# A change to a kernel

A Trainium2 kernel in Tile. Each change is traced through the code before it is run; then its result is given, and at the end why.

## The inputs

From the reference program:

~~~python
D_MODEL = 1024
BATCH = 1
SEQ = 1024
DEPTH = 2
N_MIXERS = 2
N_ATTN_LAYERS = (DEPTH + 1) // 2
N_POOL_LAYERS = DEPTH // 2
N_HEADS = 8
HEAD_DIM = D_MODEL // (2 * N_HEADS)
V_DIM = 2 * HEAD_DIM
QK_WIDTH = 2 * N_HEADS * HEAD_DIM
ROT_DIM = HEAD_DIM // 4
ROPE_THETA = 500000.0
Q_BLOCK = 128
SUBLN_EPS = 1e-5
POOL_WINDOWS = (2, 4, 8, 16)
N_POOL_GROUPS = len(POOL_WINDOWS)
POOL_GROUP_DIM = D_MODEL // N_POOL_GROUPS
N_GROUPS = 4
EXPERTS_PER_GROUP = 8
N_EXPERTS = N_GROUPS * EXPERTS_PER_GROUP
TOP_K = 2
D_EXPERT = D_MODEL // 2
MOE_BLOCK = 128
ROUTER_BIAS_SCALE = 0.01
DEEPNORM_ALPHA = (2 * DEPTH) ** 0.25
DEEPNORM_BETA = (8 * DEPTH) ** -0.25
LN_EPS = 1e-5
CHUNK = 64
EPS = 1e-6
ROPE_THETA_2 = 10000.0
RET_HEADS = 4
RET_HEAD_DIM = 64
RET_WIDTH = RET_HEADS * RET_HEAD_DIM
MLA_HEADS = 8
MLA_NOPE = 64
MLA_ROPE = 32
MLA_V = 64
MLA_WIDTH = MLA_HEADS * MLA_V
MLA_Q_RANK = 256
MLA_KV_RANK = 128
GLA_HEADS = 4
GLA_DK = 32
GLA_DV = 64
GLA_KWIDTH = GLA_HEADS * GLA_DK
def setup_inputs(seed=0):
    out = dict(first_inputs(seed))
    for name, value in second_inputs(seed + 1).items():
        if name != "x":
            out[name + "_2"] = value
    return out
def setup_inputs(seed=0):
    import zlib
    import numpy as np
    out = dict(_drawn_inputs(seed))
    spreads = {}
    factors = {'attn_lk1': 3.566,
     'attn_lq2': 4.2,
     'attn_sub_g': 4.379,
     'pool_scale': 6.112,
     'moe_b_grp_router': 6.973,
     'moe_b_exp_router': 5.045,
     'norm_w_2': 6.9,
     'ada_b_2': 2.87,
     'mla_q_norm_2': 8.0,
     'w_uq_2': 2.723,
     'mla_kv_norm_2': 8.0,
     'gla_b_g2_2': 8.0,
     'gla_norm_2': 8.0,
     'final_norm_2': 2.874}
    for name, (base, spread) in spreads.items():
        noise = np.random.default_rng([zlib.crc32(name.encode()), seed]).standard_normal(out[name].shape)
        drawn = base * np.exp(spread * noise) if base else spread * noise
        out[name] = jnp.asarray(drawn.astype(out[name].dtype))
    for name, factor in factors.items():
        out[name] = (out[name] * factor).astype(out[name].dtype)
    return out
~~~

## The kernel

This version passes the check below. Parts that the changes do not touch are left out, as marked.

~~~python
import math
from contextlib import ExitStack
import numpy as np
import concourse.bass as bass
import concourse.tile as tile
from concourse import mybir
from concourse.bass import ds
F32 = mybir.dt.float32
F32R = mybir.dt.float32r
BF16 = mybir.dt.bfloat16
I32 = mybir.dt.int32
AF = mybir.ActivationFunctionType
ALU = mybir.AluOpType
AX = mybir.AxisListType
PSUM = bass.MemoryType.PSUM
S = 1024
D = 1024
P = 128
NT = S // P
KD = D // P
NH = 8
# ... lines 22 to 53 left out
    same = ch[:, None] == ch[None, :]
# ... lines 55 to 57 left out
class Ctx:
# ... lines 59 to 61 left out
    def name(self, s):
        self.n += 1
        return f"{s}_{self.n}"
    def split(self, src, hi, lo, hi_eng="act"):
        nc = self.nc
        if hi_eng == "act":
            nc.scalar.activation(hi, src, AF.Copy)
        elif hi_eng == "dve":
            nc.vector.tensor_copy(hi, src)
        else:
            nc.gpsimd.tensor_copy(hi, src)
        (nc.gpsimd if hi_eng == "pool" else nc.vector).tensor_tensor(lo, src, hi.bitcast(F32), op=ALU.subtract)
# ... lines 74 to 78 left out
    def transpose_split(self, src, hi, lo, ps, scale=None):
        nc = self.nc
        for g in range(2):
            tp = ps.tile([P, 4, P], F32, tag="tp", name=self.name("tp"))
# ... lines 83 to 85 left out
    def load_raw(self, view, pool, tag):
        raw = pool.tile([P, 2048], F32, tag=tag, name=self.name("wraw"))
        a, b = view.shape[1:]
        raw = raw.rearrange("p (a b) -> p a b", b=b)
        self.nc.sync.dma_start(raw, view)
        return raw
    def split_w(self, raw, pool, tag, lo_eng=None):
        a, b = raw.shape[1:]
        w = pool.tile([P, 2, a, b], F32R, tag=tag, name=self.name("wcut"))
        hi, lo = w[:, 0], w[:, 1]
        self.nc.scalar.activation(hi, raw, AF.Copy)
        (lo_eng or self.nc.vector).tensor_tensor(lo, raw, hi.bitcast(F32), op=ALU.subtract)
# ... lines 98 to 102 left out
class Weights:
    def __init__(self, g, slots, cut):
        self.g, self.cut = g, cut
        self.use(slots)
    def use(self, slots, turn=0):
        self.slots, self.turn = slots, turn
    def load(self, view):
        raw = self.g.load_raw(view, *self.slots[self.turn % len(self.slots)])
        self.turn += 1
        return raw
    def split(self, raw, lo_eng=None):
        return self.g.split_w(raw, *self.cut, lo_eng)
def phase_qkv(g, x_in, v_sb, fill):
# ... lines 116 to 118 left out
    with tc.tile_pool(name="p1", bufs=1) as p1, tc.tile_pool(name="p1w", bufs=2) as pw, \
         tc.tile_pool(name="p1ps", bufs=2, space=PSUM) as ps:
# ... lines 121 to 131 left out
        for b in range(4):
            for wi, dst in ((0, qd), (1, kd)):
                c0 = wi * D + b * 256
                raw, first = piece(c0) if first is None else first, None
# ... lines 136 to 175 left out
            raw = piece(c0)
# ... lines 177 to 184 left out
class Attention:
# ... lines 186 to 212 left out
    def spare(self):
# ... lines 214 to 216 left out
    def load(self, h):
        g, nc, a = self.g, self.g.nc, self.g.a
        qk = self.qk[h] = []
        for m in range(2):
            r = 2 * h + m
            q, kh, kl = (self.pk[h % 2].tile([P, S], F32R, tag=f"{n}{m}", name=g.name(n)) for n in ("q", "kh", "kl"))
            nc.sync.dma_start(q.bitcast(F32), a["qd"][r].rearrange("s d t -> (s d) t"))
            for half in range(2):
                nc.sync.dma_start(kh[64 * half:64 * half + 64].bitcast(F32), a["kd"][r, 0])
                nc.sync.dma_start(kl[64 * half:64 * half + 64].bitcast(F32), a["kd"][r, 1])
            qk.append((q, kh, kl))
    def tile(self):
        return self.PS.tile([P, S], F32, tag="S", name=self.g.name("S"))
    def scores(self, h, i):
        g, nc, B = self.g, self.g.nc, self.g.nc.vector
# ... lines 232 to 263 left out
        B.scalar_tensor_tensor(f, sm[0], self.nlam, f, op0=ALU.mult, op1=ALU.mult)
# ... lines 265 to 314 left out
    def turn_out(self, h):
        nc, o = self.g.nc, self.oraw.pop(h)
        tp = self.tile()
# ... lines 318 to 320 left out
    def run(self, oT, fill):
        g, tc = self.g, self.g.tc
        self.oT = oT
        with tc.tile_pool(name="p2k", bufs=1) as pk, tc.tile_pool(name="p2c", bufs=1) as pc, tc.tile_pool(name="p2p", bufs=2) as self.pp, \
             tc.tile_pool(name="p2ps", bufs=4, space=PSUM) as self.PS:
            self.pk.append(pk)
            self.lambdas(pc)
            self.last = pc.tile([P, NT], F32, name="osq_last")
            st = {}
            order = (("long", 0, 0), ("long", 1, 1), ("short", 2, 2), ("short", 0, 0), ("long", 2, 1), ("short", 1, 1))
            for n in range(4 * NH + 2):
                for kind, step, lag in order:
                    u = n - lag
                    if not 0 <= u < 4 * NH:
                        continue
                    h, k = divmod(u, 4)
                    i = k if kind == "short" else 7 - k
                    if step == 0:
                        if kind == "long" and k == 0:
                            if h + 1 < NH:
                                self.load(h + 1)
                            self.oraw[h] = self.pp.tile([P, NT, P], F32, tag="oraw", name=g.name("oraw"))
                            self.s0[h] = self.pp.tile([P, NT], F32, tag="s0", name=g.name("s0"), bufs=3)
                            fill(h)
                        st[kind, u] = self.scores(h, i)
                    elif step == 1:
                        st[kind, u] = self.turn(st[kind, u], i)
                    else:
                        self.out(st.pop((kind, u)), h, i)
                        if kind == "short" and k == 3:
                            self.norm(h)
                if n % 4 == 3 and n >= 7:
                    self.turn_out(n // 4 - 1)
            self.turn_out(NH - 1)
ALPHA = 4.0 ** 0.25
def layer_norm(g, pool, z, dst, gb, eps=1e-5):
# ... lines 357 to 369 left out
def spread_norm(g, pool, z, gb, eps=1e-5):
# ... lines 371 to 384 left out
def load_gb(g, pool, tag, layer, n):
    gb = pool.tile([P, 2, D], F32, tag=tag, name=g.name("gb"))
    for j, a in enumerate((g.a["ln_g"], g.a["ln_b"])):
        g.nc.sync.dma_start(gb[:, j], a[layer, n:n + 1].broadcast_to([P, D]))
    return gb
class Moe:
    def __init__(self, g, layer, wp, pool, h, hd, yd):
        self.g, self.l, self.wp, self.rt, self.h, self.hd, self.yd = g, layer, wp, pool, h, hd, yd
# ... lines 393 to 400 left out
        wg, wu, wd = (a[n][layer] for n in ("moe_w_gate", "moe_w_up", "moe_w_down"))
        rows = lambda w, kb: w[kb * 512:kb * 512 + 512].rearrange("(k p) c -> p k c", p=P)
        cols = lambda w, n: w[:, n * 512:n * 512 + 512].rearrange("(k p) c -> p k c", p=P)
        self.views, self.raws = [], []
# ... lines 405 to 410 left out
        for _ in range(n):
# ... lines 412 to 416 left out
    def turn(self, t, ps, pool):
# ... lines 418 to 420 left out
        for q in range(2):
            tp = ps.tile([P, 4, P], F32, tag="tp", name=g.name("tp"))
# ... lines 423 to 429 left out
        lp = ps.tile([P, 512], F32, tag="tp", name=g.name("lp"))
# ... lines 431 to 436 left out
    def temp(self, pool, lead, T, trail, n, dt=F32):
        lead, trail = tuple(lead), tuple(trail)
# ... lines 439 to 441 left out
        return x[:, 0:math.prod(shape)].rearrange(f"p ({' '.join(names)}) -> p {' '.join(names)}", **dict(zip(names, shape)))
# ... lines 443 to 453 left out
    def route(self, t0, t1, pool, ps):
        g, nc = self.g, self.g.nc
        T, B = t1 - t0, nc.vector
        ts = slice(t0, t1)
        lg = self.lg[:, ts]
        if t0 == 0:
# ... lines 460 to 463 left out
            self.idx = pool.tile([P, 2, 32], I32, name=g.name("idx"))
            self.sg = pool.tile([P, 32], F32, name=g.name("sg"))
            self.sums(ps, "tb", bufs=2)
# ... lines 467 to 490 left out
        if t1 == NT:
            self.slots()
# ... lines 493 to 496 left out
        B.tensor_reduce(gp, gx, axis=AX.X, op=ALU.add)
# ... lines 498 to 502 left out
        B.tensor_scalar(dp, dl, 1.0, None, op0=ALU.add)
# ... lines 504 to 507 left out
        if t1 == NT:
# ... lines 509 to 518 left out
            self.nround = pool.tile([P, 1], I32, name=g.name("nround"))
            B.tensor_copy(self.nround, rn)
    def sums(self, ps, tag, **kw):
        self.tb, self.tg = (ps.tile([P, n, 32], F32, tag=tag, name=self.g.name("tb"), **kw) for n in (2, 1))
    def windows(self, pool, t0, t1):
        g, B, T, ts = self.g, self.g.nc.vector, t1 - t0, slice(t0, t1)
# ... lines 525 to 532 left out
        self.sum(self.tb, A, Bm[:, :, :, 0:2], t0, t1)
# ... lines 534 to 543 left out
    def slots(self):
        self.g.nc.vector.tensor_scalar(self.idx, self.tb, 2.0 * S, None, op0=ALU.add)
    def slot_gates(self):
        self.g.nc.vector.tensor_copy(self.sg, self.tg[:, 0])
    def gather(self, xg, idx):
        self.g.nc.gpsimd.indirect_dma_start(out=xg, out_offset=None, in_=self.hd,
            in_offset=bass.IndirectOffsetOnAxis(ap=idx, axis=0), bounds_check=S - 1, oob_is_err=False)
    def x_t(self, xg, pool, ps):
        g = self.g
        xh = pool.tile([P, KD, P], F32R, tag="xgh", name=g.name("xgh"))
        xl = pool.tile([P, KD, P], F32R, tag="xgl", name=g.name("xgl"))
        g.transpose_split(xg.rearrange("p (k d) -> p k d", d=P), xh, xl, ps)
        return xh, xl
    def gate_up(self, wg, wu, x, pool, ps, lo_eng=None):
        g, nc = self.g, self.g.nc
        acc = [ps.tile([P, 512], F32, tag=f"acc{j}", name=g.name("gu")) for j in range(2)]
        for kb in range(2):
            for j, w in enumerate((wg, wu)):
                if w is None:
                    wh, wl = self.next_w(lo_eng)
                else:
                    wh, wl = self.wp.split(self.wp.load(w[kb * 512:kb * 512 + 512].rearrange("(k p) c -> p k c", p=P)))
                for k in range(4):
                    kk = 4 * kb + k
                    g.mm3(acc[j], x[0][:, kk], x[1][:, kk], wh[:, k], wl[:, k], kk == 0, kk == KD - 1)
# ... lines 569 to 572 left out
    def down(self, wd, sg, gate, yidx, pool, ps, no_dep):
# ... lines 574 to 576 left out
        tp = ps.tile([P, 4, P], F32, tag="tp", name=g.name("tp"))
        sv = sg.rearrange("p (k d) -> p k d", d=P)
        for k in range(4):
            nc.tensor.transpose(tp[:, k], sv[:, k], g.ident)
        g.split(tp, hh, hl)
        y = pool.tile([P, D], F32, tag="yo", name=g.name("yo"))
        for n in range(2):
            if wd is None:
                wh, wl = self.next_w()
            else:
                wh, wl = self.wp.split(self.wp.load(wd[:, n * 512:n * 512 + 512].rearrange("(k p) c -> p k c", p=P)))
            acc = ps.tile([P, 512], F32, tag="accy", name=g.name("accy"))
            for k in range(4):
                g.mm3(acc, hh[:, k], hl[:, k], wh[:, k], wl[:, k], k == 0, k == 3)
            if n == 0:
                nc.scalar.activation(y[:, 0:512], acc, AF.Copy, scale=gate)
            else:
                nc.vector.tensor_scalar(y[:, 512:1024], acc, gate, None, op0=ALU.mult)
        st = nc.gpsimd.indirect_dma_start(out=self.yd, out_offset=bass.IndirectOffsetOnAxis(ap=yidx, axis=0), in_=y, in_offset=None,
                                          bounds_check=2 * S - 1, oob_is_err=False)
        if no_dep is not None:
# ... lines 598 to 604 stand in the diff
        with tc.tile_pool(name=g.name("moex"), bufs=1, **near) as xp, tc.tile_pool(name=g.name("moe"), bufs=2, **near) as pool, \
             tc.tile_pool(name=g.name("moeps"), bufs=2, space=PSUM, **near) as ps:
            xgs = [xp.tile([P, D], F32, name=g.name("xg")) for _ in range(2)]
            for x in xgs:
                nc.gpsimd.memset(x, 0.0)
            no_dep = []
            self.gather(xgs[0], self.idx[:, 0, 0:1])
            self.gather(xgs[1], self.idx[:, 0, 1:2])
            pend = None
# ... lines 614 to 621 stand in the diff
                    x = self.x_t(xgs[(e + 1) % len(xgs)], pool, ps)
                if pend is not None:
                    pe, psg = pend
# ... lines 625 to 630 stand in the diff
                self.sums(ps, "tp")
                for t0 in (0, 4):
                    self.gates(self.windows(self.rt, t0, t0 + 4), t0, t0 + 4)
                self.slots()
                self.slot_gates()
                with tc.For_i(0, 32, 1) as e:
                    ic = pool.tile([P, 2, 1], I32, tag="ic", name=g.name("ic"))
                    nc.vector.tensor_copy(ic, self.idx[:, :, ds(e, 1)])
                    gc = pool.tile([P, 1], F32, tag="gc", name=g.name("gc"))
                    nc.vector.tensor_copy(gc, self.sg[:, ds(e, 1)])
                    self.gather(xgs[0], ic[:, 0])
                    x = self.x_t(xgs[0], pool, ps)
                    one = lambda w: w[ds(e, 1)].rearrange("o r c -> (o r) c")
                    sg = self.gate_up(one(wg), one(wu), x, pool, ps)
# ... lines 645 to 651 stand in the diff
        return z
def consts(g, pool, tmp):
    nc, a = g.nc, g.a
    g.ident = pool.tile([P, P], F32, name="ident")
    nc.sync.dma_start(g.ident, a["ident"])
    g.iota = pool.tile([P, P], F32, name="iota")
    nc.sync.dma_start(g.iota, a["iota"])
    tri = tmp.tile([P, P], F32, name="tri_f")
# ... lines 660 to 667 left out
    nc.vector.tensor_scalar(g.rounds, g.iota[:, 0:8], 128.0, 128.0, op0=ALU.mult, op1=ALU.add)
    g.tcode = pool.tile([P, 2, NT, 2], F32, name="tcode")
    nc.sync.dma_start(g.tcode, a["tcode"])
    g.mhalf = pool.tile([P, 8], F32, name="mhalf")
    nc.vector.memset(g.mhalf, -0.5)
    g.mone = pool.tile([P, 8], F32, name="mone")
    nc.vector.memset(g.mone, -1.0)
# ... lines 675 to 681 stand in the diff
    with tc.tile_pool(name=g.name("pl"), **near) as pool, tc.tile_pool(name=g.name("plps"), space=PSUM, **near) as ps:
        def cut(t):
            ah, al = (pool.tile([P, KD, P], F32R, tag=tag, name=g.name(tag)) for tag in ("ah", "al"))
            n = KD // len(act)
            for ks in firsts if t == 0 else (order,):
                for j in range(len(act)):
                    k = [x for x in ks if x // n == j]
                    if k:
                        k0, k1 = min(k), max(k) + 1
                        g.split(act[j][:, k0 - j * n:k1 - j * n, t * P:t * P + P], ah[:, k0:k1], al[:, k0:k1])
            return ah, al
        def mm(acc, a, n, ks):
            for k in ks:
                wh, wl = W[2 * n + k // 4]
                g.mm3(acc, a[0][:, k], a[1][:, k], wh[:, k % 4], wl[:, k % 4], k == order[0], k == order[-1])
        a = cut(0)
        for t in range(NT):
            z = h[t]
            acc = [ps.tile([P, 512], F32, tag=f"acc{n}", name=g.name("acc"), bufs=1) for n in range(2)]
            nxt = cut(t + 1) if t + 1 < NT else None
            if t == NT - 2:
                released()
            if t == 0:
                for ks in firsts:
                    for n in range(2):
                        mm(acc[n], a, n, ks)
            for n in range(2):
                if t > 0:
                    mm(acc[n], a, n, order)
                    if n == 0:
                        hT = moe.turn(t - 1, ps, pool)
                    else:
                        moe.logits(t - 1, hT, ps)
                zn = z[:, n * 512:n * 512 + 512]
# ... lines 716 to 721 stand in the diff
        g.mm3(acc, wh[:, k, col:col + P], wl[:, k, col:col + P], xh[:, k], xl[:, k], k == 0, k == nk - 1)
class Pooling:
# ... lines 724 to 737 stand in the diff
        g = self.g
        acc = ps.tile([P, 512], F32, tag="acc", name=g.name("acc"))
        t_gemm(g, *w, m * P, *x[half], acc)
        g.nc.scalar.activation(self.chunk(gi, m)[:, half * 512:half * 512 + 512], acc, AF.Copy)
    def features(self, gi, m, pool):
        g, nc = self.g, self.g.nc
        w, u = 2 << gi, self.chunk(gi, m)
# ... lines 745 to 751 left out
        nc.vector.tensor_mul(first[:, :w], cur[:, :w], self.mavg[:, gi, :w])
# ... lines 753 to 755 left out
    def group(self, gi, ps):
        g, nc = self.g, self.g.nc
        ph, pl = (self.R.tile([P, 2, S], F32R, tag=tag, name=g.name("ph")) for tag in ("r6", "r7"))
        for m in range(2):
            g.split(self.chunk(gi, m), ph[:, m], pl[:, m])
        gh, gl = (x[:, 2 * gi:2 * gi + 2] for x in self.wg)
        for m in range(2):
            for half in range(2):
                acc = ps.tile([P, 512], F32, tag="acc", name=g.name("acc"))
                sl = slice(half * 512, half * 512 + 512)
                t_gemm(g, gh, gl, m * P, ph[:, :, sl], pl[:, :, sl], acc, 2)
# ... lines 767 to 772 stand in the diff
        nc.sync.dma_start(self.ls, a["pool_scale"].rearrange("o (k p) -> p (o k)", p=P))
        self.y = [self.H.tile([P, 4, S], F32, tag="wcut", name=g.name("yT")) for _ in range(2)]
        for half in range(2):
            for j in range(2):
                for m in range(2):
# ... lines 778 to 793 stand in the diff
        for j in (2, 3):
            self.group(self.order[j], ps)
def mod_rows(g, layer, blk, pool, buf, state):
    nc, a = g.nc, g.a
    if "c" not in state:
        c = pool.tile([P, KD], F32, tag="c", name="c_raw", bufs=1)
        nc.sync.dma_start(c, a["c_2"].rearrange("o (k p) -> p (o k)", p=P))
        ce = pool.tile([P, KD], F32, tag="ce", name="c_exp", bufs=1)
# ... lines 802 to 821 left out
def mod_store(g, md, pool, ps, state):
    if "sum" not in state:
        return
    nc = g.nc
    layer, sl, s = state.pop("sum")
    acc = ps.tile([P, 512], F32, tag="tp", name=g.name("mod"))
    nc.tensor.matmul(acc[0:1], state["one"], s, start=True, stop=True)
    b = pool.tile([1, 512], F32, tag="adab", name=g.name("adab"), bufs=1)
    nc.sync.dma_start(b, g.a["ada_b_2"][layer:layer + 1, sl])
    nc.vector.tensor_add(b, acc[0:1], b)
# ... lines 832 to 856 stand in the diff
        B.tensor_scalar(cs[:, 0], cs[:, 0], -2.0, 1.0, op0=ALU.mult, op1=ALU.add)
        B.tensor_scalar(cs[:, 1], cs[:, 1], cst[:, 2 + j:3 + j], None, op0=ALU.mult)
        nc.sync.dma_start(rd[j, :, :, sl].rearrange("a p t -> p a t"), cs)
class Second:
    def __init__(self, g, H, R, md, zd, mixd, rd, qrd, xnext):
        self.g, self.H, self.R = g, H, R
        self.md, self.zd, self.mixd, self.rd, self.qrd, self.xnext = md, zd, mixd, rd, qrd, xnext
    def pool(self, name, bufs, **kw):
        return self.g.tc.tile_pool(name=self.g.name(name), bufs=bufs, reuse_waits="tile", **kw)
    def h(self, shape, dtype=F32):
# ... lines 867 to 881 stand in the diff
        nc.scalar.activation(junk, x, AF.Square, accum_out=ss)
        nc.vector.tensor_scalar(ss, ss, 1.0 / D, 1e-6, op0=ALU.mult, op1=ALU.add)
        return g.rsqrt(pool, ss, [P, 1])
    def take_input(self, t, x, pool, hn=None):
        g, nc = self.g, self.g.nc
        hn = pool.tile([P, D], F32, tag="hn", name=g.name("hn")) if hn is None else hn
        rs = self.rms(x, hn, pool)
        nc.vector.scalar_tensor_tensor(hn, x, rs, self.mod[:, 0], op0=ALU.mult, op1=ALU.mult)
        nc.gpsimd.tensor_tensor(hn, hn, self.mod[:, 1], op=ALU.add)
        return hn
    def turn_input(self, t, hn, tp=None):
        g, nc = self.g, self.g.nc
        if tp is None:
            tp = self.PS.tile([P, S], F32, tag="tp", name=g.name("tp"))
        tp = tp.rearrange("p (k t) -> p k t", t=P)
        for k in range(KD):
            nc.tensor.transpose(tp[:, k], hn[:, k * P:k * P + P], g.ident)
        g.split(tp, *(x[:, :, t % 4 * P:t % 4 * P + P] for x in self.x2[t // 4]))
    def piece(self, c0):
        g, nc = self.g, self.g.nc
        raw = self.W.tile([P, KD, P], F32, tag="wraw", name=g.name("wraw"))
        if c0 is None:
            self.low_load(raw)
        else:
            nc.sync.dma_start(raw, g.a["w_in_2"][self.l][:, c0:c0 + P].rearrange("(k p) c -> p k c", p=P))
        wh = self.W.tile([P, KD, P], F32R, tag="whi", name=g.name("whi"))
        wl = self.W.tile([P, KD, P], F32R, tag="wlo", name=g.name("wlo"))
        g.split(raw, wh, wl)
        return wh, wl
    def next_piece(self):
        w = self.ahead
        self.todo = self.todo[1:]
        self.ahead = self.piece(self.todo[0]) if self.todo else None
        return w
    def tcol(self):
        wh, wl = self.next_piece()
        acc = self.ps("A")
        for half in range(2):
            t_gemm(self.g, wh, wl, 0, *self.x2[half], acc[:, half * 512:half * 512 + 512])
# ... lines 921 to 923 left out
    def natural(self, dst):
# ... lines 925 to 927 left out
        tp = self.ps("B").rearrange("p (t c) -> p t c", c=P)
        for t in range(NT):
            nc.tensor.transpose(tp[:, t], v[:, t * P:t * P + P], g.ident)
        nc.vector.tensor_copy(dst, tp)
    def first_tile(self):
        wh, wl = self.next_piece()
        acc = self.ps("A")
        for half in range(2):
            t_gemm(self.g, wh, wl, 0, *self.x2[half], acc[:, half * 512:half * 512 + 512])
            if half == 0:
                self.turn_input(NT - 1, self.last, self.ps("B"))
        return acc
    def rope64(self, acc, dst):
        g, B = self.g, self.g.nc.vector
        f, u = self.t4("ta"), self.t4("tb")
# ... lines 943 to 947 left out
    def low_load(self, raw):
        g, nc = self.g, self.g.nc
        nc.gpsimd.memset(raw, 0.0)
        wv = g.a["w_in_2"][self.l].rearrange("(k p) c -> p k c", p=P)
        for dc, sc, n in ((0, 2464, 16), (64, 1408, 32), (96, 1424, 16), (112, 1408, 16)):
            nc.sync.dma_start(raw[:, :, dc:dc + n], wv[:, :, sc:sc + n])
# ... lines 954 to 957 left out
    def store_mix(self, v, z, chunk):
        g, nc = self.g, self.g.nc
        nc.vector.tensor_mul(z, v, z)
        hi, lo = self.t4("tb"), self.t4("lo")
        g.split(z, hi.bitcast(F32R), lo.bitcast(F32R))
        nc.sync.dma_start(self.mixd[0, chunk * P:chunk * P + P], hi)
        nc.sync.dma_start(self.mixd[1, chunk * P:chunk * P + P], lo)
    def head_norm(self, mix, gain):
        g, nc = self.g, self.g.nc
        sq = [self.t4(tag) for tag in ("tb", "lo")]
        for c in range(2):
            nc.scalar.activation(sq[c], mix[:, c], AF.Square)
            ss = self.ps("B")
            for half in range(2):
                sl = slice(half * 512, half * 512 + 512)
# ... lines 973 to 976 left out
        for c in range(2):
            if gain is None:
# ... lines 979 to 983 left out
        B, G = nc.vector, nc.gpsimd
# ... lines 985 to 995 left out
            ps = self.ps("B")
# ... lines 997 to 1026 left out
        B = nc.vector
# ... lines 1028 to 1033 left out
        lp = self.ps("B")
# ... lines 1035 to 1039 left out
        B.tensor_scalar(la, lp, 0.0, None, op0=ALU.min)
# ... lines 1041 to 1043 left out
        cp = self.ps("B")
# ... lines 1045 to 1057 left out
        B.scalar_tensor_tensor(kl, gk, ks, kl, op0=ALU.mult, op1=ALU.mult)
        B.scalar_tensor_tensor(ken, gk, ks, en, op0=ALU.mult, op1=ALU.mult)
        B.scalar_tensor_tensor(kep, gk, ks, ep, op0=ALU.mult, op1=ALU.mult)
# ... lines 1061 to 1063 left out
        B, G = nc.vector, nc.gpsimd
# ... lines 1065 to 1075 left out
            ps1, ps2 = self.ps("B"), self.ps("B")
# ... lines 1077 to 1183 left out
        ss = self.ps("B")
# ... lines 1185 to 1197 left out
        r = self.ps("B")
        for half in range(2):
# ... lines 1200 to 1203 left out
    def mla(self, late, early):
        g, nc, a, l = self.g, self.g.nc, self.g.a, self.l
        B = nc.vector
# ... lines 1207 to 1212 left out
        for k in range(2):
            raw = early.tile([P, 8, 96], F32, tag="uw", name=g.name("uq"))
# ... lines 1215 to 1231 left out
        acc_tile = lambda: self.PS.tile([P, S], F32, tag="S", name=g.name("S"))
# ... lines 1233 to 1239 left out
        for grp in range(2):
# ... lines 1241 to 1245 left out
            nc.sync.dma_start(self.qrd[0, grp], hi)
            nc.sync.dma_start(self.qrd[1, grp], u)
# ... lines 1248 to 1252 left out
        g.split(self.lowcum[64:96, 0], kr[0], kr[1])
# ... lines 1254 to 1256 left out
        def heads(pair):
# ... lines 1258 to 1260 left out
            for half in range(2):
                sl = slice(half * 512, half * 512 + 512)
                w2 = lambda w: w[:, 2 * pair:2 * pair + 2].rearrange("p h d -> p (h d)")
                g.mm3(acc[:, sl], w2(wk[0]), w2(wk[1]), kvlat[:, 0, sl], kvlat[:, 1, sl], True, True)
            for q in range(2):
                g.split(acc[64 * q:64 * q + 64], ks[q][0:64, 0], ks[q][0:64, 1])
            acc = qgemm(wq, pair * P)
            for q in range(2):
# ... lines 1269 to 1272 left out
                for j in range(2):
                    nc.sync.dma_start(qs[q][64:96, j].bitcast(F32), self.qrd[j, h // 4, 32 * (h % 4):32 * (h % 4) + 32])
# ... lines 1275 to 1283 left out
        on = {}
        todo = []
        for pair in range(4):
            for j in range(16):
                i = j // 2 % 4 if j % 2 else 7 - j // 2 % 4
                todo.append((2 * pair + (j + j // 8) % 2, i))
        st = {}
        for n in range(len(todo) + 4):
            if n < len(todo):
                h, i = todo[n]
                if n % 16 == 0:
                    on[h // 2] = late.tile([P, S], F32, tag="on", name=g.name("on"))
                ks, qs = sets[h // 2]
                st[n] = self.attend_scores(qs[h % 2], ks[h % 2], i, early, late)
            if n >= 4:
                h, i = todo[n - 4]
                self.attend_out(st.pop(n - 4), i, h, v_sb, on[h // 2])
                if (n - 4) % 16 == 15:
                    pair = h // 2
                    z = t4("z")
                    nc.sync.dma_start(z, self.zd[pair * P:pair * P + P])
# ... lines 1305 to 1309 left out
            if n % 16 == 3 and n < 64:
                self.load_out(n // 16, late)
    def attend_scores(self, qs, ks, i, pool, late):
        g, nc = self.g, self.g.nc
        B = nc.vector
        n = (i + 1) * P
        small = i < 4
        s = (self.PSs if small else self.PS).tile([P, 512 if small else S], F32, tag="S", name=g.name("S"))
# ... lines 1318 to 1329 left out
        p = late.tile([P, 512], F32, tag="ps", name=g.name("ps"), bufs=2) if small else self.t4("p")
# ... lines 1331 to 1333 left out
        return [s, p, late]
# ... lines 1335 to 1347 left out
    def attend_out(self, st, i, h, v_sb, on):
        nc = self.g.nc
        s, pT, _ = st
# ... lines 1351 to 1355 left out
    def load_out(self, piece, pool):
# ... lines 1357 to 1361 left out
        for q in range(2):
            raw = pool.tile([P, 2, 512], F32, tag="z", name=g.name("wo"), bufs=1)
            r0 = kb * 512 + q * 256
            nc.sync.dma_start(raw, a["w_out_2"][l][r0:r0 + 256, n * 512:n * 512 + 512].rearrange("(k p) c -> p k c", p=P))
            g.split(raw, hi[:, 2 * q:2 * q + 2], lo[:, 2 * q:2 * q + 2], "pool")
        self.wo.append((hi, lo))
    def load_mix(self, t, pool):
        g, nc = self.g, self.g.nc
        m = pool.tile([P, 2, KD, P], F32R, tag="mx", name=g.name("mx"))
        for a0, a1 in ((0, 5), (6, 8), (5, 6)) if t < 2 else ((0, 8),):
            for j in range(2):
                nc.sync.dma_start(m[:, j, a0:a1].bitcast(F32), self.mixd[j, a0 * P:a1 * P, t * P:t * P + P].rearrange("(k p) t -> p k t", p=P))
        return m
    def output(self, t, x, m, gt, d):
        g, nc = self.g, self.g.nc
        acc = self.PS.tile([P, S], F32, tag="acc", name=g.name("acc"))
        order = (0, 1, 2, 3, 4, 6, 7, 5)
        for n in range(2):
            for k in order:
# ... lines 1381 to 1384 left out
    def weights(self):
        self.wes = ExitStack()
        self.W = self.wes.enter_context(self.pool("W2", 2))
    def layer(self, l, xres, finish):
# ... lines 1389 to 1392 left out
        with self.pool("mla", 1) as late, self.pool("mle", 1) as early, self.pool("mlps", 2, space=PSUM) as self.PSs, self.pool("mlpb", 3, space=PSUM) as self.PS:
            self.mla(late, early)
        self.weights()
        with self.pool("ox", 2) as pool, self.pool("om", 2) as pm, self.pool("oc", 1) as pc, self.pool("oxps", 2, space=PSUM) as self.PS:
            hn = [pool.tile([P, D], F32, tag="hn", name=g.name("hn"))]
            x = pool.tile([P, D], F32, tag="x", name=g.name("x"))
            ms = [self.load_mix(t, pm) for t in range(2)]
            gt = pc.tile([P, D], F32, tag="gt", name=g.name("gt"))
            for t in range(NT):
                if t > 0:
                    hn.append(pool.tile([P, D], F32, tag="hn", name=g.name("hn")))
                    x = pool.tile([P, D], F32, tag="x", name=g.name("x"))
                if t > 1:
                    ms.append(self.load_mix(t, pm))
                nc.sync.dma_start(x, xres[t * P:t * P + P])
# ... lines 1408 to 1414 stand in the diff
                    continue
                nc.sync.dma_start(self.xnext[t * P:t * P + P], x)
                self.take_input(t, x, pool, hn[t])
                if t > 0:
                    self.turn_input(t - 1, hn[t - 1])
            self.last = hn[NT - 1]
def b2_consts(g, pool, tmp):
    nc, a = g.nc, g.a
    def load(name, shape):
        t = pool.tile(shape, F32, name="c_" + name)
        nc.sync.dma_start(t, a[name])
        return t
    g.r_dm = load("r_dm", [P, 4, P])
    g.r_kw = load("r_kw", [P, 4])
    g.r_qw = load("r_qw", [P, 2, P])
    g.r_sd = load("r_sd", [P, 2])
    g.bones = load("bones", [P, P])
    g.tri16 = load("tri16", [P, P])
    g.gmask = load("gmask", [P, 2, P])
# ... lines 1434 to 1438 left out
    qm = tmp.tile([P, P], F32, name="qm_f")
# ... lines 1440 to 1445 left out
INPUTS = ["x", "attn_w_qkv", "attn_w_o", "attn_lq1", "attn_lk1", "attn_lq2", "attn_lk2", "attn_sub_g", "pool_w_in",
          "pool_w_grp", "pool_scale", "pool_w_out", "ln_g", "ln_b", "moe_w_grp_router", "moe_b_grp_router",
# ... lines 1448 to 1450 left out
def program(tc, a, out):
    nc = tc.nc
    g = Ctx(tc, a)
    dram = lambda name, shape: nc.dram_tensor(name, shape, F32).ap()
    a["qd"], a["kd"] = dram("qd", (16, 2, 64, S)), dram("kd", (16, 2, 64, S))
    hd, h2d, yd = dram("hd", (S, D)), dram("h2d", (S, D)), dram("yd", (2 * S, D))
    hd1, yd1 = dram("hd1", (S, D)), dram("yd1", (2 * S, D))
    md, zd, mixd, rd = dram("md", (2, 3 * D)), dram("zd", (512, S)), dram("mixd", (2, D, S)), dram("rd", (2, 2, P, S))
    qrd = dram("qrd", (2, 2, P, S))
    x1d, x2d = dram("x1d", (S, D)), dram("x2d", (S, D))
    x_in, out = a["x"][0], out[0]
    lam_init = 0.8 - 0.6 * math.exp(0.0)
    pool_of = lambda name, **kw: tc.tile_pool(name=g.name(name), bufs=1, **kw)
    rows = lambda ap, t: ap[t * P:t * P + P]
    with pool_of("const") as cp, ExitStack() as r2:
        with pool_of("tmp") as tmp:
            consts(g, cp, tmp)
        near = lambda name, bufs, **kw: tc.tile_pool(name=g.name(name), bufs=bufs, reuse_waits="tile", **kw)
        right, st = ExitStack(), ExitStack()
        with pool_of("pk0") as pk, pool_of("v") as vp:
            v_sb = vp.tile([P, NT, D], F32, name="v_sb")
# ... lines 1472 to 1474 left out
            def fill(j, pool, ps):
                for x in blocks[j]:
                    mod_store(g, md, pool, ps, state)
                    mod_rows(g, x // 6, x % 6, pool, at.spare, state)
                if j == 10:
                    mod_store(g, md, pool, ps, state)
                elif j == 11:
                    at.load(0)
            phase_qkv(g, x_in, v_sb, fill)
            oT = right.enter_context(near("o", 1, side="right")).tile([P, NH, S], F32, name="oT")
            ex = ExitStack()
            ep, raws = ex.enter_context(near("ex", 4, side="right")), []
            at.run(oT, lambda h: raws.append(g.load_raw(proj_piece(a["attn_w_o"][0], h - 4), ep, "w")) if h >= 4 else None)
        H, R = r2.enter_context(near("H", 4)), r2.enter_context(near("R", 1))
        cut, slots = (H, "wcut"), [(R, f"r{j}") for j in range(4, 8)]
        W = [g.split_w(raw, *cut) for raw in raws]
        ex.close()
        hs = [R.tile([P, 2, D], F32, tag=f"r{j}", name=f"h{j}") for j in range(4)]
        h = [hs[t // 2][:, t % 2] for t in range(NT)]
        for j in range(4):
            nc.sync.dma_start(hs[j], x_in[2 * j * P:2 * j * P + 2 * P].rearrange("(t p) d -> p t d", p=P))
        wp = Weights(g, slots[:3], cut)
        with near("rt", 1) as rt:
            moe = Moe(g, 0, wp, rt, h, hd, yd)
            gb = load_gb(g, R, "r7", 0, 0)
            moe.prefetch(3)
            def released():
# ... lines 1502 to 1529 stand in the diff
            out_piece(wx, "w")
            out_piece(*cut)
        wp.use(slots[:3])
        with near("rt1", 1) as rt:
            moe1 = Moe(g, 1, wp, rt, h, hd1, yd1)
            gb = load_gb(g, R, "r7", 1, 0)
            moe1.prefetch(3)
# ... lines 1537 to 1555 stand in the diff
                    L.turn_input(t, hn)
            L.last = hn
        def finish(t, x, y, pool):
            if t == 0:
                L.fn = pool.tile([P, D], F32, tag="fn", name="fn", bufs=1)
                nc.sync.dma_start(L.fn, a["final_norm_2"][None, :].broadcast_to([P, D]))
            rs = L.rms(x, y, pool)
            nc.vector.scalar_tensor_tensor(y, x, rs, L.fn, op0=ALU.mult, op1=ALU.mult)
            nc.sync.dma_start(rows(out, t), y)
        L.layer(0, x1d, None)
        L.layer(1, x2d, finish)
        L.wes.close()
def kernel(**inputs):
# ... lines 1569 to 1579 left out
    out = nc.dram_tensor("out_0_dram", (1, S, D), F32, kind="ExternalOutput").ap()
# ... lines 1581 to 1584 left out
~~~

## The check

Each version is built for the chip and then run in the instruction-level simulator with its race detector on. The run must end, and the outputs must be finite and agree with the reference within bounds. A version can fail by a data race, a semaphore race, a deadlock, NaN or inf, wrong values, a read of memory that it has not written, or a refusal by the build. The simulator fills memory that was never written with NaN and refuses most reads of bytes that still belong to an earlier tile. Tile gives a tile its slot at its first write; tiles of one tag take their slots in the order in which the code first writes them, while other ready work may be reordered; a deadlock over slots is found when the kernel is built.

## Change 1, to the kernel above

~~~diff
--- before.py
+++ after.py
@@ -598,7 +598,7 @@
             for o in no_dep:
                 g.tc.declare_no_dep(st.ins, o.ins, reason="other rows")
             no_dep.append(st)
-    def run(self, fill=None):
+    def run(self, spare, ahead):
         g, nc, tc, a, l = self.g, self.g.nc, self.g.tc, self.g.a, self.l
         wg, wu, wd = a["moe_w_gate"][l], a["moe_w_up"][l], a["moe_w_down"][l]
         near = dict(reuse_waits="tile")
@@ -614,8 +614,6 @@
             x = self.x_t(xgs[0], pool, ps)
             for e in range(32):
                 sg = self.gate_up(None, None, x, pool, ps, None if e else nc.gpsimd)
-                if fill is not None:
-                    fill(e, xp)
                 if e + 2 < 32:
                     self.gather(xgs[(e + 2) % len(xgs)], self.idx[:, 0, e + 2:e + 3])
                 if e + 1 < 32:
@@ -625,6 +623,8 @@
                     self.down(None, psg, self.sg[:, pe:pe + 1], self.idx[:, 1, pe:pe + 1], pool, ps, no_dep)
                 pend = (e, sg)
             self.down(None, pend[1], self.sg[:, 31:32], self.idx[:, 1, 31:32], pool, ps, no_dep)
+            ahead()
+            self.wp.use(spare)
             nr = nc.values_load(self.nround[0:1, 0:1], min_val=0, max_val=7, skip_runtime_bounds_check_because="a count of comparisons")
             with tc.For_i(0, nr, 1):
                 nc.vector.tensor_scalar(self.pos, self.pos, -float(P), None, op0=ALU.add)
@@ -645,7 +645,7 @@
                     self.down(one(wd), sg, gc, ic[:, 1], pool, ps, None)
     def combine(self, t, y, pool, gb):
         g, nc, z = self.g, self.g.nc, self.h[t]
-        nc.sync.dma_start(y, self.yd.rearrange("(k t p) d -> t p k d", k=2, p=P)[t])
+        self.loaded = nc.sync.dma_start(y, self.yd.rearrange("(k t p) d -> t p k d", k=2, p=P)[t])
         nc.gpsimd.tensor_tensor(y[:, 0], y[:, 0], y[:, 1], op=ALU.add)
         nc.vector.scalar_tensor_tensor(z, z, ALPHA, y[:, 0], op0=ALU.mult, op1=ALU.add)
         spread_norm(g, pool, z, gb)
@@ -675,7 +675,7 @@
 def proj_piece(w, j):
     n, kb = divmod(j, 2)
     return w[kb * 512:kb * 512 + 512, n * 512:n * 512 + 512].rearrange("(k p) c -> p k c", p=P)
-def proj_ln(g, W, act, order, late, h, gb, moe, released):
+def proj_ln(g, W, act, order, late, h, gb, moe, released, fill=None):
     nc, tc = g.nc, g.tc
     near = dict(bufs=2, reuse_waits="tile")
     firsts = (order[:-late], order[-late:])
@@ -716,6 +716,8 @@
                 nc.vector.scalar_tensor_tensor(zn, zn, ALPHA, acc[n], op0=ALU.mult, op1=ALU.add)
             layer_norm(g, pool, z, z, gb)
             a = nxt
+            if fill is not None:
+                fill(t, pool)
         moe.logits(NT - 1, moe.turn(NT - 1, ps, pool), ps)
 def t_gemm(g, wh, wl, col, xh, xl, acc, nk=KD):
     for k in range(nk):
@@ -724,14 +726,12 @@
     order = (3, 2, 1, 0)
     def __init__(self, g, wp, H, R):
         self.g, self.wp, self.H, self.R = g, wp, H, R
-        self.raws = [self.load(gi) for gi in self.order[:2]]
-    def load(self, gi):
+    def load(self, gi, tag):
         a = self.g.a
-        return self.wp.load(a["pool_w_grp"][0].rearrange("g (c p) d -> p (g c) d", p=P) if gi is None else
-                            a["pool_w_in"][0][:, gi * 256:gi * 256 + 256].rearrange("(k p) c -> p k c", p=P))
+        return self.g.load_raw(a["pool_w_grp"][0].rearrange("g (c p) d -> p (g c) d", p=P) if gi is None else
+                            a["pool_w_in"][0][:, gi * 256:gi * 256 + 256].rearrange("(k p) c -> p k c", p=P), self.R, tag)
     def start(self):
-        self.ws = [self.wp.split(self.raws.pop(0)) for _ in range(2)]
-        self.raws += [self.load(self.order[2]), self.load(None)]
+        self.ws = [self.wp.split(self.load(gi, tag)) for gi, tag in zip(self.order, ("r4", "r5"))]
     def chunk(self, gi, m):
         return self.y[gi // 2][:, 2 * (gi % 2) + m]
     def gemm(self, gi, m, half, w, x, ps):
@@ -767,6 +767,7 @@
                 nc.scalar.activation(self.chunk(gi, m)[:, sl], acc, AF.Copy, scale=self.ls[:, 2 * gi + m:2 * gi + m + 1])
     def run(self, x, pool, ps, after):
         g, nc, a = self.g, self.g.nc, self.g.a
+        raws = [self.load(self.order[2], "r7"), self.load(None, "r5")]
         self.mavg = pool.tile([P, 4, 16], F32, name="mavg")
         nc.sync.dma_start(self.mavg, a["mavg"])
         self.ls = pool.tile([P, KD], F32, name="ls")
@@ -778,16 +779,15 @@
                     self.gemm(self.order[j], m, half, self.ws[j], x, ps)
                     if half == 1:
                         self.features(self.order[j], m, pool)
-        w = self.wp.split(self.raws.pop(0))
-        self.wg = self.wp.split(self.raws.pop(0))
-        self.raws.append(self.load(self.order[3]))
+        w, self.wg = (self.wp.split(raw) for raw in raws)
+        raw = self.load(self.order[3], "r4")
         for j in (2, 3):
             for m in range(2):
                 for half in range(2):
                     self.gemm(self.order[j], m, half, w, x, ps)
                 self.features(self.order[j], m, pool)
             if j == 2:
-                w = self.wp.split(self.raws.pop(0))
+                w = self.wp.split(raw)
             else:
                 after()
             self.group(self.order[j - 2], ps)
@@ -832,25 +832,25 @@
     nc.sync.dma_start(md[layer:layer + 1, sl], b)
 def rope_tables(g, pool, rd, part):
     nc, a = g.nc, g.a
-    B, n = nc.vector, S // 16
-    cst = pool.tile([P, 4], F32, tag="rc_c", name=g.name("ropec"))
+    B, n = nc.vector, S // 4
+    cst = pool.tile([P, 4], F32, tag="rc_c", name=g.name("ropec"), bufs=1)
     nc.sync.dma_start(cst[:, 0:2], a["inv"])
     nc.sync.dma_start(cst[:, 2:4], a["rsgn"])
     sl = slice(part * n, part * n + n)
-    pi = pool.tile([P, n], I32, tag="rc_i", name=g.name("posi"))
+    pi = pool.tile([P, n], I32, tag="rc_i", name=g.name("posi"), bufs=1)
     nc.sync.dma_start(pi, a["positions_2"][:, sl].broadcast_to([P, n]))
-    pf = pool.tile([P, n], F32, tag="rc_f", name=g.name("posf"))
+    pf = pool.tile([P, n], F32, tag="rc_f", name=g.name("posf"), bufs=1)
     B.tensor_copy(pf, pi)
     for j in range(2):
-        an = pool.tile([P, n], F32, tag="rc_a", name=g.name("an"))
+        an = pool.tile([P, n], F32, tag="rc_a", name=g.name("an"), bufs=1)
         B.tensor_scalar(an, pf, cst[:, j:j + 1], None, op0=ALU.mult)
-        q = pool.tile([P, n], F32, tag="rc_n", name=g.name("nn"))
+        q = pool.tile([P, n], F32, tag="rc_n", name=g.name("nn"), bufs=1)
         B.tensor_scalar(q, an, 1.0 / (2 * math.pi), 12582912.0, op0=ALU.mult, op1=ALU.add)
         B.tensor_scalar(q, q, 12582912.0, None, op0=ALU.subtract)
         for cc in (6.28125, 4059.0 / 2 ** 21, 2 * math.pi - 6.28125 - 4059.0 / 2 ** 21):
             B.scalar_tensor_tensor(an, q, -cc, an, op0=ALU.mult, op1=ALU.add)
         B.tensor_scalar(an, an, 3.1415925, -3.1415925, op0=ALU.min, op1=ALU.max)
-        cs = pool.tile([P, 2, n], F32, tag="rc_o", name=g.name("cs"))
+        cs = pool.tile([P, 2, n], F32, tag="rc_o", name=g.name("cs"), bufs=1)
         nc.scalar.activation(cs[:, 1], an, AF.Sin)
         nc.scalar.activation(cs[:, 0], an, AF.Sin, scale=0.5)
         B.tensor_mul(cs[:, 0], cs[:, 0], cs[:, 0])
@@ -867,15 +867,16 @@
         return self.H.tile(shape, dtype, tag="wcut", name=self.g.name("h"))
     def r(self, j, shape, dtype=F32):
         return self.R.tile(shape, dtype, tag=f"r{j}", name=self.g.name("r"))
-    def start_layer(self, l, pool, tmp=None):
-        g, nc = self.g, self.g.nc
-        self.x2 = [[self.h([P, KD, 512], F32R) for part in range(2)] for half in range(2)]
-        self.mod = pool.tile([P, 2, D], F32, tag="mod", name=g.name("mod"), bufs=1)
-        nw = (tmp or pool).tile([P, D], F32, tag="hn", name=g.name("nw"))
+    def load_mod(self, l, pool, tag, tmp, ttag):
+        g, nc = self.g, self.g.nc
+        self.mod = pool.tile([P, 2, D], F32, tag=tag, name=g.name("mod"))
+        nw = tmp.tile([P, D], F32, tag=ttag, name=g.name("nw"))
         nc.sync.dma_start(self.mod[:, 0], self.md[l:l + 1, D:2 * D].broadcast_to([P, D]))
         nc.sync.dma_start(self.mod[:, 1], self.md[l:l + 1, 0:D].broadcast_to([P, D]))
         nc.sync.dma_start(nw, g.a["norm_w_2"][l:l + 1].broadcast_to([P, D]))
         nc.vector.scalar_tensor_tensor(self.mod[:, 0], self.mod[:, 0], 1.0, nw, op0=ALU.add, op1=ALU.mult)
+    def start_layer(self):
+        self.x2 = [[self.h([P, KD, 512], F32R) for part in range(2)] for half in range(2)]
     def rms(self, x, junk, pool):
         g, nc = self.g, self.g.nc
         ss = pool.tile([P, 1], F32, tag="ss", name=g.name("ss"))
@@ -1408,7 +1409,8 @@
                 if t == 0:
                     nc.sync.dma_start(gt, self.md[l:l + 1, 2 * D:3 * D].broadcast_to([P, D]))
                     if finish is None:
-                        self.start_layer(l + 1, pc, pool)
+                        self.load_mod(l + 1, pc, "mod", pool, "hn")
+                        self.start_layer()
                 self.output(t, x, ms[t], gt, hn[t])
                 if finish is not None:
                     finish(t, x, hn[t], pool)
@@ -1502,28 +1504,31 @@
                 right.close()
                 wp.use(slots[:3] + [(right.enter_context(near("wx", 1, side="right")), "w")] + slots[3:], 3)
                 moe.prefetch(1)
-            proj_ln(g, W, [oT], tuple(range(8)), 1, h, gb, moe, released)
-            moe.run(lambda e, pool: rope_tables(g, pool, rd, e // 2) if e % 2 == 0 else None)
+            proj_ln(g, W, [oT], tuple(range(8)), 1, h, gb, moe, released, lambda t, pool: rope_tables(g, pool, rd, t) if t < 4 else None)
+            pooling = Pooling(g, wp, H, R)
+            def ahead():
+                pooling.start()
+                gbs.append(load_gb(g, R, "r6", 0, 1))
+            gbs = []
+            moe.run([wp.slots[3], slots[3]], ahead)
             right.close()
         wp.use(slots[:2])
-        pooling = Pooling(g, wp, H, R)
         with near("pm", 2) as pool, near("pmps", 4, space=PSUM) as ps:
             with near("hT", 1, side="right") as tp:
                 x2 = [[tp.tile([P, KD, 512], F32R, name=f"pool_{half}{part}") for part in range(2)] for half in range(2)]
                 with near("cb0ps", 2, space=PSUM) as tps:
-                    gb = load_gb(g, R, "r6", 0, 1)
                     for t in range(NT):
-                        if t % 4 == 0:
-                            ys = [H.tile([P, 2, 2, D], F32, tag="wcut", name=g.name("y")) for _ in range(2)]
-                        if t == 4:
-                            pooling.start()
-                        z = moe.combine(t, ys[t // 2 % 2][:, t % 2], pool, gb)
+                        if t % 2 == 0:
+                            y = H.tile([P, 2, 2, D], F32, tag="wcut", name=g.name("y"))
+                        z = moe.combine(t, y[:, t % 2], pool, gbs[0])
                         sl = slice(t % 4 * P, t % 4 * P + P)
                         g.transpose_split(z.rearrange("p (k d) -> p k d", d=P), *(x[:, :, sl] for x in x2[t // 4]), tps)
                 W = []
                 def out_piece(pool, tag):
                     W.append(g.split_w(wp.load(proj_piece(a["pool_w_out"][0], len(W))), pool, tag))
-                pooling.run(x2, pool, ps, lambda: out_piece(*cut))
+                late = tc.issue_after(moe.loaded.ins)
+                with late:
+                    pooling.run(x2, pool, ps, lambda: out_piece(*cut))
             w1 = ExitStack()
             wx = w1.enter_context(near("wo", 2, side="right"))
             out_piece(wx, "w")
@@ -1537,19 +1542,18 @@
             order = tuple(2 * gi + m for gi in pooling.order for m in range(2))
             proj_ln(g, W, pooling.y, order, 2, h, gb, moe1, lambda: None)
             w1.close()
-            with near("wx1", 1, side="right") as wx:
+            with near("wx1", 1) as wx:
                 wp.use(slots[:3] + [(wx, "w")] + slots[3:], 3)
-                moe1.run()
+                gbs, L = [], Second(g, H, R, md, zd, mixd, rd, qrd, x2d)
+                moe1.run([(wx, "w"), slots[0]], lambda: (gbs.append(load_gb(g, R, "r6", 1, 1)), L.load_mod(0, R, "r7", R, "r5")))
         cp2 = r2.enter_context(pool_of("const2", side="right"))
         with pool_of("tmp2", side="right") as tmp:
             b2_consts(g, cp2, tmp)
-        L = Second(g, H, R, md, zd, mixd, rd, qrd, x2d)
         L.weights()
         with L.pool("cb1", 2) as pool, L.pool("cb1ps", 2, space=PSUM) as L.PS:
-            gb = load_gb(g, R, "r6", 1, 1)
-            L.start_layer(0, pool)
+            L.start_layer()
             for t in range(NT):
-                x = moe1.combine(t, R.tile([P, 2, D], F32, tag=("r4", "r5", "r7")[t % 3], name=g.name("y")), pool, gb)
+                x = moe1.combine(t, R.tile([P, 2, D], F32, tag=("r4", "r5")[t % 2], name=g.name("y")), pool, gbs[0])
                 nc.sync.dma_start(rows(x1d, t), x)
                 hn = L.take_input(t, x, pool)
                 if t < NT - 1:
~~~

### Trace

1. Hunks in order.
- `Moe.run(spare, ahead)`: `fill(e, xp)` leaves the expert loop. `ahead()` and `self.wp.use(spare)` come before the overflow `For_i`.
- `combine`: keeps the `y` load as `self.loaded`.
- `proj_ln`: calls `fill(t, pool)` after each token tile.
- `Pooling`: loads name their R tags. `start` uses r4, r5. `run` uses r7, r5, then r4.
- `rope_tables`: `n` goes from 64 to 256, all tags `bufs=1`.
- `start_layer` is split into `load_mod` (tags passed in) and `start_layer` (`x2` only).
- `layer`: `load_mod(l + 1, pc, "mod", pool, "hn")`.
- `program`, layer 0: rope for t < 4 in `proj_ln`. `pooling.start()` and `gb` (r6) move before the loop. Spare is `[wp.slots[3], slots[3]]`. One `y` per two tiles. `issue_after` wraps `pooling.run`.
- `program`, layer 1: `wx1` loses `side="right"`. `gb` r6, `mod` r7 and `nw` r5 come before the loop. Spare is wx, r4. Combine uses r4, r5.

2. Rope coverage. Parts 0..3 with n = 256 write `rd` columns 0:256, 256:512, 512:768 and 768:1024, so all 1024 are covered. `pi` is read into `pf`. For j = 0, `an`, `q` and `cs` are last read before or by the `rd` DMA, and j = 1 then takes the same single slots. No tile waits on a later reader. The new bytes per partition in pool "pl" are 16 + 4×1024 + 2048, about 6 KiB. The total at that point needs pool sizes from omitted lines and cannot be formed. The operands are unchanged in kind: SBUF on VectorE and ScalarE.

3. Layer 0 spare slots. After `released()`, `wp.slots` is r4, r5, r6, wx, r7. So `wp.slots[3]` is (wx, "w") and `slots[3]` is (R, "r7"). The argument is evaluated after `proj_ln`, and wx stays open until `right.close()`. In the loop body each `self.wp.split(self.wp.load(...))` consumes its raw at once. Six pieces alternate wx, r7, wx, r7, wx, r7. Neither holds a tile that lives across the loop: the r7 `gb` of `proj_ln` had its last read in the last `layer_norm`.

4. wcut count across the layer 0 loop. H has 4 slots of 16 KiB, since `[P, 2, 8, 256]` F32R is 16384 bytes. `start` writes `ws[0]` and `ws[1]`, whose raws in r4 and r5 die at the split. Both cuts live until `pooling.run`, which leaves 2 slots for the loop. Can the body run on two? In `gate_up` each cut is read by four `mm3` calls and is then dead, and `down` does the same. One slot would be enough, so no cycle arises here. How the builder treats a tag with tiles live across a `For_i` is not something the Trainium skill says. The count alone gives no shortage. `gb` in r6 follows the last expert raw in r6, which is split before it.

5. wcut in the layer 0 combine. Live: `ws[0]`, `ws[1]`. t = 0 writes y(0,1), count 3. t = 2 writes y(2,3), count 4. t = 4 needs the slot of y(0,1), last read by `scalar_tensor_tensor(z, z, ALPHA, y[:, 0], ...)` at t = 1, which depends on no later work. t = 6 takes the slot of y(2,3). Each half `y[:, t % 2]` has shape [P, 2, D] and is DMA-written before its read. In `pooling.run` `self.y[1]` takes the slot of y(4,5) after t = 5; `self.y[0]` is first written only in the j = 2 loop. Their first write follows a gemm on `x[0]`, and the combine does not need it. The count is again 4.

6. wcut in `pooling.run`. `w` takes the slot of y(6,7), free after t = 7; `self.wg` and `self.y[0]` need the slots of `ws[0]` and `ws[1]`, freed after the gemms of half 1. The next `w = split(raw)` needs the slot of the first `w`, freed after the j = 2 gemms. `after()` takes the slot of the second `w` after the j = 3 gemms. Live at peak: y, y, wg, w, which is 4.

7. R tags in `pooling.run`. `raws` is r7 (group 1 weights) and r5 (group matrices), both split after the first loop. `raw` r4 is split at j = 2. `group` writes `ph` in r6 and `pl` in r7. r6 is free after `gbs[0]` is read at t = 7. r7 is free once its raw is split, which is before the first `group` at j = 2. `after()` loads through `wp.use(slots[:2])` at turn 0, so r4, whose raw was split at j = 2. The pairing of weights to groups holds: `zip(order, ("r4", "r5"))` gives 3 and 2 for `ws[0]` and `ws[1]`, then `order[2]`, `None`, `order[3]`.

8. `issue_after(moe.loaded.ins)`. `loaded` is the t = 7 load on the sync queue. The sync DMAs of `pooling.run` (two raws, `mavg`, `ls`, r4, out piece) queue behind it. Does the t = 7 load depend on any of them? It needs the y(6,7) slot, freed at t = 3, and `yd`. Neither comes from `pooling.run`, so the edge closes no cycle. It is an issue edge only, and data order still comes from the tile accesses.

9. Layer 1 ahead. `gb` goes into r6 and `mod` into r7, 8 KiB in a tag sized 8 KiB by the raws. `nw` goes into r5 and dies at the `scalar_tensor_tensor`. The loop uses wx and r4, neither of which is held. `md` rows for layer 0 were stored by `mod_store` during `phase_qkv`, so the moved read finds them written. `wx1` now opens on the left above rt1 and closes before it, so the nesting is proper. It costs 8 KiB on either side.

10. Layer 1 combine. y alternates r4 and r5. y(t+2) waits for the reads of y(t), which need only `h`. `mod` in r7 is read by `take_input` for t = 0..7, and r7 no longer carries a y. `start_layer` declares four wcut tiles, and no cut survives `moe1.run`. Later r7 users sit in omitted lines, after the last `take_input`.

11. `load_mod` in `layer`. `mod` loses `bufs=1`, but `pc` is `self.pool("oc", 1)`, so the slot count stays one. `nw` keeps tag "hn" in the pool of 2. At t = 0, `hn[0]` is declared first and written later in `output`, while `nw` is written first and dies at once. `hn[1]` then takes the slot of `nw`.

12. Tiles written before the loop and read after it. `ws`, `gbs[0]` and `mod` are written outside the `For_i`, so they are written even when `nr` is 0. `gbs` is bound before `ahead` runs. The pools `rt` and `right` hold none of them, because all live in R or H, which stay open.

13. Weighing. No certain fault came out of the steps. The remaining risks are the 6 KiB growth of "pl", whose total cannot be formed, and the held wcut tiles across the dynamic loop. The riskiest new access is the loop's `wcut` split beside the live `ws` pair. It is closed by `near("H", 4)` together with `self.wp.split(self.wp.load(...))`, which needs one slot at a time. The forecast is a pass, with a build refusal or a slot deadlock as the less likely outcomes.

Verdict before the run: it passes the check (chance of passing: 66 in 100).

### Result

The version deadlocked.

~~~text
DeadlockException: Deadlock detected!
Tile wcut_1979_11123 (needed by I-11021, BassTileLoopBlock from kernel.py::629) is waiting for a slot of tag 'wcut' of pool 'H_938' (bufs=4); only 2 of that tag's slots are held (by wcut_1960_11003, wcut_1962_11008), but this control-flow block can't start until as many are free as its body uses.
If the tiles on a line above must be live at the same time, raise bufs= for their tag or give some of them another tag.
  line 1585, in kernel: with tile.TileContext(nc) as tc:
~~~

## Trying a fix

The message has the block from kernel.py::629, the overflow `tc.For_i(0, nr, 1)`, waiting for `wcut` slots of the pool with bufs=4. The two held are the cuts that `pooling.start()` makes in `ahead()`, the `self.ws` pair; they live until `pooling.run`, after the block. Two are free, so the body needs more: its six splits, four in `gate_up` and two in `down`, likely rotate over all four. The block claims them before it starts, so step 4's one-at-a-time count does not apply. The change set this off by splitting before the loop. A repair must keep `wcut` empty across it and keep the early loads: raws in r4 and r5 can wait, as the body loads through wx and r7. Layer 1's `ahead` writes no `wcut`.

~~~diff
--- before.py
+++ after.py
@@ -732,5 +732,5 @@
                             a["pool_w_in"][0][:, gi * 256:gi * 256 + 256].rearrange("(k p) c -> p k c", p=P), self.R, tag)
     def start(self):
-        self.ws = [self.wp.split(self.load(gi, tag)) for gi, tag in zip(self.order, ("r4", "r5"))]
+        self.raws = [self.load(gi, tag) for gi, tag in zip(self.order, ("r4", "r5"))]
     def chunk(self, gi, m):
         return self.y[gi // 2][:, 2 * (gi % 2) + m]
@@ -1514,4 +1514,5 @@
             right.close()
         wp.use(slots[:2])
+        pooling.ws = [wp.split(raw) for raw in pooling.raws]
         with near("pm", 2) as pool, near("pmps", 4, space=PSUM) as ps:
             with near("hT", 1, side="right") as tp:
~~~

No `wcut` tile now spans the block, so all four slots can be free at its start. The splits follow it and precede the combine, where two cuts and two y tiles make four, as steps 5 and 6 counted. The raws hold r4 and r5, tags the body does not use. No space is added. What remains is a fault hidden behind the deadlock, such as the `issue_after` edge; a pass is the likelier outcome. Chance of passing: 80 in 100.

The patched version passed the check.

The pass confirms that with the split behind the loop the block gets its slots; that the body takes all four stays an inference. The patch cures the fault for the check and was not run on a chip. It keeps both early loads and gives up the early cuts. "A repair must keep `wcut` empty" is too strong: the message also offers more `bufs`, or another tag for some of the tiles. The pair and the body both split through `wp`, so another `cut` argument for `Weights` alone would move both to one tag and not part them.

## Why change 1 failed

The rule comes from the message: a control-flow block cannot start until as many slots of a tag are free as its body uses, where, as here, the body uses none of the tiles that hold the others. A holder whose readers all depend on work in the block can never release its slot in time. Before the change `pooling.start()` ran at `t == 4` of the combine, so no cut of the pair was live at loop entry.

On a chip. The build stops while the instructions are being ordered, so no program exists and nothing reaches a chip.

The trace in hindsight. Step 4 came to the place and closed it wrongly with "One slot would be enough, so no cycle arises here." It counted slots tile by tile, as in unrolled code, while the block claims them at entry. Step 13 repeats this in "which needs one slot at a time". The trace left the builder's treatment of the loop open and still forecast a pass.

Steps 3 and 9 hold: the loop's raw tags have no live holder, so no shortage follows there. The peaks of four in steps 5 and 6 also hold in the patched version, because the pair is cut just before the combine.

The other risk named, growth of "pl", did not appear: the patched version passes with `rope_tables` as the change left it.

To carry over. When a tile is first written ahead of a control-flow block such as `For_i` and still has a reader after it, check whether the body allocates under the same tag. If the body uses none of the tiles that hold slots of that tag, the slots left free at entry must be as many as the body uses. The number of tiles of that tag in the whole body, up to the tag's `bufs`, is a safe upper bound for that (six tiles on four free slots passed in the first kernel); the body's peak of live tiles can be too low.
